# A change to a kernel

A Trainium2 kernel in Tile. Each change is traced through the code before it is run; then its result is given, and at the end why.

## The inputs

From the reference program:

~~~python
D_MODEL = 1024
BATCH = 1
SEQ = 256
DEPTH = 2
N_BRANCH = 4
HEAD_DIM = 64
BRANCH_WIDTH = D_MODEL // N_BRANCH
N_HEADS = BRANCH_WIDTH // HEAD_DIM
NORM_EPS = 1e-6
RW_DECAY_LORA = 64
RW_AAA_LORA = 64
RW_GATE_LORA = 128
RW_DECAY_SCALE = 0.606531
RW_LN_EPS = 64e-5
SB_BLOCK = 128
RET_CHUNK = 128
RET_GN_EPS = 1e-5
ROPE_BASE = 10000.0
CONV_WIDTH = 31
CONV_LN_EPS = 1e-5
D_FF = 2816
N_EXPERTS = 8
TOP_K = 2
D_FF_EXPERT = 1408
MOE_BLOCK = 256
RW_IN = 3 * BRANCH_WIDTH + RW_DECAY_LORA + RW_AAA_LORA + RW_GATE_LORA
SB_IN = 3 * BRANCH_WIDTH
RET_IN = 4 * BRANCH_WIDTH
CONV_IN = 2 * BRANCH_WIDTH
N_IN = RW_IN + SB_IN + RET_IN + CONV_IN
MIX_SPLITS = [RW_IN, RW_IN + SB_IN, RW_IN + SB_IN + RET_IN]
RW_SPLITS = [BRANCH_WIDTH, 2 * BRANCH_WIDTH, 3 * BRANCH_WIDTH,
             3 * BRANCH_WIDTH + RW_DECAY_LORA, 3 * BRANCH_WIDTH + RW_DECAY_LORA + RW_AAA_LORA]
RMS_EPS = 1e-6
ROPE_THETA = 500000.0
SSD_HEAD_DIM = 64
SSD_D_INNER = D_MODEL
SSD_GROUPS = 4
def setup_inputs(seed=0):
    out = dict(first_inputs(seed))
    for name, value in second_inputs(seed + 1).items():
        if name != "x":
            out[name + "_2"] = value
    return out
def setup_inputs(seed=0):
    import zlib
    import numpy as np
    out = dict(_drawn_inputs(seed))
    spreads = {}
    factors = {'rw_k_k': 3.319,
     'rw_ln_b': 8.0,
     'sb_q_norm': 2.706,
     'conv_b': 6.321,
     'conv_ln_b': 8.0,
     'even_conv_b_2': 6.727,
     'even_q_norm_2': 8.0,
     'even_k_norm_2': 8.0,
     'odd_norm_w_2': 6.285,
     'odd_q_norm_2': 8.0,
     'odd_k_norm_2': 8.0}
    for name, (base, spread) in spreads.items():
        noise = np.random.default_rng([zlib.crc32(name.encode()), seed]).standard_normal(out[name].shape)
        drawn = base * np.exp(spread * noise) if base else spread * noise
        out[name] = jnp.asarray(drawn.astype(out[name].dtype))
    for name, factor in factors.items():
        out[name] = (out[name] * factor).astype(out[name].dtype)
    return out
~~~

## The kernel

This version passes the check below. Parts that the changes do not touch are left out, as marked.

~~~python
import math
from contextlib import ExitStack
import numpy as np
import concourse.bacc as bacc
import concourse.bass as bass
import concourse.tile as tile
from concourse import mybir
from concourse.bass_utils import run_bass_kernel_spmd
F32 = mybir.dt.float32
F32R = mybir.dt.float32r
BF16 = mybir.dt.bfloat16
I32 = mybir.dt.int32
AF = mybir.ActivationFunctionType
ALU = mybir.AluOpType
AX = mybir.AxisListType
PSUM = bass.MemoryType.PSUM
T = 256
D = 1024
KT = 8
L = 2
NE = 8
FFT = 22
EFT = 11
NEG = -1.0e30
MR = 3
CONV_LAG = 2000
RW_SCALE = 0.606531
NEWTON = -0.703952253
SS_SCALE = 1.0 / (16.0 * -NEWTON ** 3)
def _const_tables():
# ... lines 31 to 44 left out
        same = i[:, None] // (2 * b) == i[None, :] // (2 * b)
# ... lines 46 to 68 left out
    c2 = {"pcos": tm(np.concatenate([co, co], 1)), "psin": tm(np.concatenate([-si, si], 1))}
    c3 = {"iota": np.broadcast_to(1000.0 + i[None, :], (128, 128)), "riota": np.broadcast_to(8.0 - np.arange(8)[None, :], (128, 8))}
    m = {}
    m["identb"] = np.eye(128)
# ... lines 73 to 105 left out
PE_ = {}
# ... lines 107 to 110 left out
    _n += _w
PE_N = _n
class _WS:
    def __init__(self, K, ap, w, spare=None):
        self.K, self.ap, self.w, self.i, self.spare = K, ap, w, 0, spare or {}
        self.raw, self.parts = [], []
        self.n_raw = self.n_parts = 0
    def ahead(self, n_raw, n_parts):
        K = self.K
        while self.n_raw < max(n_raw, n_parts):
            r = K.rawp.tile([128, 1024], F32, tag="raw", name=K.nm("raw"))
            K.nc.sync.dma_start(r, self.ap[self.n_raw])
            self.raw.append(r)
            self.n_raw += 1
        while self.n_parts < n_parts:
            if self.n_parts in self.spare:
                hi, lo = self.spare[self.n_parts]()
            else:
                hi = K.hlp.tile([128, 1024], F32R, tag="whi", name=K.nm("whi"))
                lo = K.hlp.tile([128, 1024], F32R, tag="wlo", name=K.nm("wlo"))
            K.split(self.raw.pop(0), hi, lo)
            self.parts.append((hi, lo))
            self.n_parts += 1
    def next(self):
        w, per = self.w, 1024 // self.w
        self.ahead(0, self.i // per + 1)
        hi, lo = self.parts[self.i // per]
        o = (self.i % per) * w
        self.i += 1
        return hi[:, o:o + w], lo[:, o:o + w]
def _bc(z, n):
    return z.unsqueeze(1).to_broadcast([z.shape[0], n, z.shape[-1]])
def _bc4(z, n):
    return z.unsqueeze(1).to_broadcast([z.shape[0], n, z.shape[1], z.shape[2]])
class _K:
    def __init__(self, tc, a, ctx, dbg=None):
        self.tc, self.nc, self.a, self.ctx, self.dbg = tc, tc.nc, a, ctx, dbg or {}
        nc = self.nc
        p = lambda name, **k: ctx.enter_context(tc.tile_pool(name=name, **k))
        self.cp = p("cp", bufs=1)
        self.xp = p("xp", bufs=1)
        self.rawp = p("rawp", bufs=4)
        self.hlp = p("hlp", bufs=3)
        self.pmm = p("pmm", bufs=3, space=PSUM)
        self.uid = 0
        self.clock, self.threads = 0.0, []
        self.held = {}
        self.x = self.xp.tile([128, 2, D], F32, name="x")
        self.ss = self.xp.tile([128, 2, 2], F32, name="ss")
        self.rs = self.xp.tile([128, 2, 2], F32, name="rs")
        xv = a["x"].rearrange("(t p) d -> p t d", t=2)
        nc.scalar.preload_act_table_set("exp_and_others")
        self.cst = self.cp.tile([128, C_N], F32, name="cst")
        for t in range(2):
            for q in range(2):
                s = slice(q * 512, q * 512 + 512)
                (nc.sync if q else nc.scalar).dma_start(self.x[:, t, s], xv[:, t, s])
            if t == 0:
                nc.sync.dma_start(self.cst[:, 0:128], a["cst"][:, 0:128])
        self.mb = self.cp.tile([128, M_N], BF16, name="mb")
        for t in range(2):
            for q in range(2):
                self.sumsq(t, q, self.mmt("sq").rearrange("p a b -> p (a b)"))
        self.masks_ready = False
    def ensure_masks(self, pool, tag):
        if not self.masks_ready:
            self.load_masks(self.mb, self.a["msk"], pool, tag)
            self.masks_ready = True
    def load_masks(self, dst, ap, pool, tag):
        n = dst.shape[-1]
        for o in range(0, n, 384):
            w = min(384, n - o)
            mt = pool.tile([128, 384], F32, tag=tag, bufs=2, name=self.nm("mt"))
            self.nc.gpsimd.dma_start(mt[:, :w], ap[:, o:o + w])
            self.nc.gpsimd.tensor_copy(dst[:, o:o + w], mt[:, :w])
    def nm(self, s):
        self.uid += 1
        return f"{s}_{self.uid}"
    def c(self, k):
        o, w = C_OFF[k]
        return self.cst[:, o:o + w]
    def m(self, k):
        o, w = M_OFF[k]
        return self.mb[:, o:o + w]
    def banks(self, ctx, **lanes):
        self.pmx = ctx.enter_context(self.tc.tile_pool(name=self.nm("pmx"), bufs=1, space=PSUM, reuse_waits="tile"))
        self.lanes, self.lane = lanes, "mx"
    def mx(self, name):
        return self.pmx.tile([128, 512], F32, tag=self.lane, bufs=self.lanes[self.lane], name=self.nm(name))
    def mx2(self, name):
        return self.mx(name).rearrange("p (f t) -> p f t", f=2)
    def mmt(self, name):
        return self.pmm.tile([128, 2, 256], F32, tag="mm", name=self.nm(name))
    def dump(self, key, t):
        if key in self.dbg:
            self.nc.gpsimd.dma_start(self.dbg[key], t)
    def split(self, src, hi, lo, scale=None):
        nc = self.nc
        if scale is None:
            return nc.scalar.activation(hi, src, AF.Copy), nc.vector.tensor_sub(lo, src, hi.bitcast(F32))
        else:
            nc.scalar.activation(hi, src, AF.Copy, scale=scale)
            nc.vector.scalar_tensor_tensor(lo, src, scale, hi.bitcast(F32), op0=ALU.mult, op1=ALU.subtract)
    def mm(self, out, lhsT, rhs, **kw):
        n = math.prod(rhs.shape[1:])
        rate = 4 if rhs.dtype == F32 or (rhs.dtype == F32R and n < 256) else 1
        self.clock += max(n, 64) * rate / 2400.0
        return self.nc.tensor.matmul(out, lhsT, rhs, **kw)
    def tr(self, out, z, ident=None):
        self.clock += 128 / 1200.0
        return self.nc.tensor.transpose(out, z, self.c("ident") if ident is None else ident)
    def mm3(self, out, lh, ll, rh, rl, start, stop):
        first = self.mm(out, lh, rh, start=start, stop=False)
        self.mm(out, lh, rl, start=False, stop=False)
        self.mm(out, ll, rh, start=False, stop=stop)
        return first
    def spawn(self, gen, lane="mx", wait=0.0):
        self.threads.append([gen, lane, self.clock + wait])
    def run(self, jobs):
        while True:
            for th in self.threads:
                if th[2] <= self.clock:
# ... lines 233 to 238 left out
                    break
            else:
                self.lane = "mx"
                w = next(jobs, self) if jobs is not None else True
# ... lines 243 to 248 left out
                else:
                    return
    def pool(self, units, k):
        lane, left = self.lane, 0
        def unit(u):
            nonlocal left
            yield from u
            left -= 1
# ... lines 257 to 263 left out
    def until(self, flag):
        while not flag():
            yield 0.3
    def gemm_f(self, ws, h, nk=KT):
        hh, hl = h
        ps = self.mmt("gf")
        for f in range(2):
            for k in range(nk):
                wh, wl = ws.next()
                self.mm3(ps[:, f, :], wh, wl, hh[:, k, :], hl[:, k, :], k == 0, k == nk - 1)
                yield
        return ps
    def gemm_t(self, ws, h, between=None, after=()):
        hh, hl = h
        many = isinstance(ws, list)
# ... lines 279 to 293 left out
    def overtake(self, key, ins):
        later = self.held.pop(key, None)
        if later is not None:
            self.tc.add_manual_dep(later.ins, ins.ins.name, mybir.DependencyInfo(
                mybir.DependencyClass.NoSync, mybir.DependencyReason.DATA), reason="issue order")
    def rsqrt(self, v, y, t):
        nc = self.nc
        yi = y.bitcast(I32)
        nc.vector.tensor_scalar(yi, v.bitcast(I32), -0.5, float(0x5F1FFFF9), op0=ALU.mult, op1=ALU.add)
        for c1, c0 in ((-0.703952253, 0.703952253 * 2.38924456), (-0.5, 1.5)):
            nc.vector.tensor_mul(t, v, y)
            nc.vector.scalar_tensor_tensor(t, t, c1, y, op0=ALU.mult, op1=ALU.mult)
            nc.vector.scalar_tensor_tensor(y, t, c0, y, op0=ALU.add, op1=ALU.mult)
        return y
    def sumsq(self, t, q, junk):
        self.nc.scalar.activation(junk, self.x[:, t, q * 512:q * 512 + 512], AF.Square, scale=SS_SCALE,
                                  accum_out=self.ss[:, t, q:q + 1])
    def inv_rms(self, t):
        nc = self.nc
        v, y, w = self.ss[:, t, 0:1], self.rs[:, t, 0:1], self.rs[:, t, 1:2]
        nc.vector.tensor_scalar(v, v, self.ss[:, t, 1:2], 1e-6 * D * SS_SCALE ** 2, op0=ALU.add, op1=ALU.add)
        nc.vector.tensor_scalar(y.bitcast(I32), v.bitcast(I32), -0.5, float(0x5F1FFFF9), op0=ALU.mult, op1=ALU.add)
        for c in (-2.38924456, -3.0 / NEWTON ** 2):
            nc.vector.tensor_scalar(w, y, v, y, op0=ALU.mult, op1=ALU.mult)
            nc.vector.scalar_tensor_tensor(y, w, c, y, op0=ALU.add, op1=ALU.mult)
        return y
    def norm_tiles(self):
        return tuple(self.xp.tile([128, KT, T], F32R, tag=n, name=self.nm(n)) for n in ("hh", "hl"))
    def gain_row(self, i, tile):
        (self.nc.scalar if i == 0 else self.nc.gpsimd).dma_start(tile, self.a["gains"][i:i + 1, :].to_broadcast([128, D]))
        return tile
    def norm_half(self, t, h, gain, xn):
# ... lines 326 to 342 left out
        return last
    def out_proj(self, ap, h, nk=KT, norm=True, out=None, skew=2, spare=()):
        nc = self.nc
        hh, hl = h
# ... lines 347 to 351 left out
            def products(t, k, w):
                s = slice(t * 128, t * 128 + 128)
                return self.mm3(ps[t], hh[k][:, s], hl[k][:, s], *w, k == 0, k == nk - 1)
            def finish(t):
                self.held["add"] = nc.vector.tensor_add(self.x[:, t, c], self.x[:, t, c], ps[t])
                if out is not None:
                    nc.sync.dma_start(out.rearrange("(t p) d -> p t d", t=2)[:, t, c], self.x[:, t, c])
                elif norm:
                    self.sumsq(t, q, ps[t])
# ... lines 361 to 375 left out
    def mix_layer(self, l):
        nc, tc = self.nc, self.tc
        with ExitStack() as ctx:
            p = lambda name, **k: ctx.enter_context(tc.tile_pool(name=self.nm(name), reuse_waits="tile", **k))
# ... lines 380 to 383 left out
            c1t = bp.tile([128, C1_N], F32, name="c1t")
            lora = bp.tile([128, 768], F32, name="lora")
            grow = self.gain_row(2 * l, gp.tile([128, D], F32, tag="gth", name=self.nm("grow")))
            par = bp.tile([128, P1_N], F32, name="par1")
# ... lines 388 to 395 left out
            hp = bp.tile([128, 96], F32, name="hp")
# ... lines 397 to 410 left out
            xn = gp.tile([128, 2, D], F32, tag="gth", name=self.nm("xn"))
            h = self.norm_tiles()
            brt = lambda tag: lp.tile([128, 2, 2, T], F32R, tag=tag, name=self.nm("br"))
            br, gth = [None] * 4, [None] * 4
            def jobs():
                last = self.norm_half(0, h, grow, xn)
                vret = bp.tile([128, 2, 256], F32, name="vret")
                vsb = bp.tile([128, 2, 256], F32, name="vsb")
                pr, sp = gp.tile([128, 2, D], F32R, tag="gth", name=self.nm("gth")), (lambda: (pr[:, 0], pr[:, 1]))
# ... lines 420 to 424 left out
                rk = lp.tile([128, 4, T], F32, tag="C", name="rk")
                vpg = bp.tile([128, 4, T], F32, name="vpg")
# ... lines 427 to 436 left out
                up = bp.tile([128, 2, T + 30], F32, name="up")
                nc.gpsimd.memset(up[:, :, 0:30], 0.0)
                ps = yield from self.gemm_f(wf, h)
                ua = lp.tile([128, 2, 256], F32, tag="E", name="ua")
                nc.scalar.activation(ua, ps, AF.Copy)
                ps = yield from self.gemm_f(wf, h)
                th = self.tp.tile([128, 2, 256], F32, tag="w0", name=self.nm("th"))
                nc.scalar.activation(th, ps, AF.Tanh, scale=0.5)
                nc.vector.scalar_tensor_tensor(up[:, :, 30:], th, 1.0, ua, op0=ALU.add, op1=ALU.mult)
                cy = self.conv(up, lp.tile([128, 2, T], F32, tag="E", name="cy"), dwh, g("cb"))
                wt = _WS(self, wi[20:24], 256)
                qk = lp.tile([128, 2, 2, 256], F32, tag="A", name="sbqk")
# ... lines 449 to 453 left out
                rq = lp.tile([128, 2, 2, 256], F32, tag="B", name="rq")
# ... lines 455 to 457 left out
                gs = bp.tile([128, 2, 256], F32, name="gs")
                th = self.tp.tile([128, 2, 256], F32, tag="w0", name=self.nm("th"))
# ... lines 460 to 463 left out
                for i in (3, 2, 1):
                    gth[i] = gp.tile([128, 2, D], F32, tag="gth", name=self.nm("gth")).rearrange(
# ... lines 466 to 471 left out
            def others(qk, vsb, vret, cy):
                yield from self.sbreak(l, qk, vsb, qg8, g("kg"), brt, br)
                yield from self.until(lambda: ret)
                yield from self.retention(l, ret[0][0], vret, ret[0][1], gnh, brt, br)
                yield from self.conv_norm(l, cy, clwh, clbh, brt, br)
            def merge():
                ws = _WS(self, self.a[f"w_merge_{l}"], 128)
                mg, mh, ml = gth[3], [], []
                for fp in range(4):
                    s = slice(2 * fp, 2 * fp + 2)
                    o = mg[:, s, :]
                    for i in (3, 2, 1, 0):
                        if i:
                            gt = gth[i][:, s, :]
                        else:
                            gt = self.tp.tile([128, 2, T], F32, tag=("hs", "hc")[fp % 2], name=self.nm("g0"))
# ... lines 488 to 493 left out
                    m = self.rp.tile([128, 2, 2, T], F32R, tag=("MB", "Tn", "Tt", "AR")[fp], name=self.nm("m"))
# ... lines 495 to 498 left out
                pair = lambda *t: lambda: [lp.tile([128, D], F32R, tag=n, name=self.nm("wx")) for n in t]
# ... lines 500 to 502 left out
    def headnorm(self, ps, n, pool, eps):
        nc = self.nc
        t2 = lambda tag, shape: pool.tile(shape, F32, tag=tag, name=self.nm(tag))
        H = [128, n, 64]
        ps = ps.rearrange("p (h e) -> p h e", e=64)
        bch = lambda z: z.unsqueeze(2).to_broadcast(H)
        m, v, y, t = (t2(k, [128, n]) for k in ("hm", "hv", "hy", "ht"))
        nc.vector.reduce_sum(m, ps, axis=AX.X)
# ... lines 511 to 520 left out
    def rwkv(self, l, rk, vpg, lora, g, a0h, kah, kac, brt, br):
        nc, rp = self.nc, self.rp
        mm = self.mm
# ... lines 524 to 526 left out
        t5 = lambda tag, shape: rp.tile(shape, F32, tag=tag, name=self.nm(tag))
        FT = [128, 2, T]
        CH = [128, 2, 2, 128]
# ... lines 530 to 536 left out
        ps = self.mx2("lw")
        for c in range(2):
            mm(ps[:, c, :], tw[:, c * 128:(c + 1) * 128], w2, start=True, stop=True)
        nc.scalar.activation(sg, ps, AF.Tanh, scale=0.5)
# ... lines 541 to 555 left out
        ps = self.mx2("aa")
# ... lines 557 to 560 left out
        ps = self.mx2("vt")
# ... lines 562 to 581 left out
        AR = t5("AR", [128, 2, 2, 2, 128])
# ... lines 583 to 587 left out
        MB = t5("MB", [128, 2, 4, 128])
# ... lines 589 to 613 left out
        ps = self.mx2("bon")
# ... lines 615 to 619 left out
        BK = t5("BK", [128, 2, 256])
        ps = self.mx2("bk")
# ... lines 622 to 626 left out
        W = t5("WG", [128, 2, 4, 64])
# ... lines 628 to 667 left out
        for c in range(2):
            G = t5("WG", [128, 4, 3, 128])
# ... lines 670 to 715 left out
            def turn(c, yn):
                ps = self.mx2("yT")
                for f in range(2):
                    self.tr(ps[:, f, 0:128], yn[:, f * 128:f * 128 + 128])
                    nc.scalar.activation(y[:, f, c * 128:c * 128 + 128], ps[:, f, 0:128], AF.Identity,
                                         scale=g("lnw")[:, f:f + 1], bias=g("lnb")[:, f:f + 1])
            def later(c, yn):
                turn(c, yn)
                yield 0.0
# ... lines 725 to 737 left out
    def sbreak(self, l, qk, vsb, qg8, kg, brt, br):
        nc, mm = self.nc, self.mm
        t5 = lambda tag, shape, **k: self.tp.tile(shape, F32, tag=tag, name=self.nm(tag), **k)
# ... lines 741 to 793 left out
    def retention(self, l, rq, vret, gs, gnh, brt, br):
        nc, mm = self.nc, self.mm
        t5 = lambda tag, shape, **k: self.tp.tile(shape, F32, tag=tag, name=self.nm(tag), **k)
# ... lines 797 to 809 left out
        def values(h, e):
            hs = slice(h * 64, h * 64 + 64)
            mm(o[:, 0, hs], e[:, 0:128], vret[:, 0, hs], start=h == 0, stop=True, **kw)
            mm(o[:, 1, hs], e[:, 128:256], vret[:, 0, hs], start=False, stop=False, **kw)
            mm(o[:, 1, hs], e[:, 256:384], vret[:, 1, hs], start=False, stop=True, **kw)
# ... lines 815 to 828 left out
        ps = self.mx2("rT")
# ... lines 830 to 837 left out
    def conv(self, up, y, dwh, cb):
        nc = self.nc
        for f in range(2):
            nc.gpsimd.tensor_scalar(y[:, f, :], up[:, f, 0:T], dwh[:, f * 31:f * 31 + 1], cb[:, f:f + 1],
                                    op0=ALU.mult, op1=ALU.add)
        with self.tc.high_priority(-CONV_LAG):
            for j in range(1, 31):
                for f in range(2):
                    nc.vector.scalar_tensor_tensor(y[:, f, :], up[:, f, j:j + T], dwh[:, f * 31 + j:f * 31 + j + 1], y[:, f, :],
                                                   op0=ALU.mult, op1=ALU.add)
        return y
    def conv_norm(self, l, y, clwh, clbh, brt, br):
        nc = self.nc
        t5 = lambda tag, shape, **k: self.tp.tile(shape, F32, tag=tag, name=self.nm(tag), **k)
        ps = self.mx2("cT")
        for t in range(2):
            for f in range(2):
                self.tr(ps[:, t, f * 128:f * 128 + 128], y[:, f, t * 128:t * 128 + 128])
        m, v, ry, rt = (t5(n, [128, 2]) for n in ("cm", "cv", "cr", "ct"))
        yn = t5("hc", [128, 2, 256])
        for t in range(2):
# ... lines 859 to 863 left out
        nc.vector.tensor_scalar(v, v, 1.0 / 256.0, 1e-5, op0=ALU.mult, op1=ALU.add)
        rs = self.rsqrt(v, ry, rt)
        for t in range(2):
            nc.vector.tensor_scalar(yn[:, t, :], ps[:, t, :], m[:, t:t + 1], rs[:, t:t + 1], op0=ALU.add, op1=ALU.mult)
        yield 3.5
        ps = self.mx2("cT2")
# ... lines 870 to 881 left out
    def ffn_layer(self, l):
        nc, tc = self.nc, self.tc
        with ExitStack() as ctx:
            p = lambda name, **k: ctx.enter_context(tc.tile_pool(name=self.nm(name), reuse_waits="tile", **k))
            self.banks(ctx, mx=5)
            fp, pad, lp, tp = p("fp", bufs=1), p("pad", bufs=1), p("lp", bufs=1), p("ft", bufs=2)
            gain = self.gain_row(2 * l + 1, fp.tile([128, D], F32, name="grow"))
            xn = fp.tile([128, 2, D], F32, name="xn")
            h = self.norm_tiles()
            pad.tile([128, 24 * 256], F32, name="pad")
            uh = lp.tile([128, FFT, T], F32R, name="uh")
            ul = lp.tile([128, FFT, T], F32R, name="ul")
            pair = lambda pool=fp: [pool.tile([128, D], F32R, tag="wx", bufs=4, name=self.nm("wx")) for n in range(2)]
            late = lambda: pair(lp)
            def jobs():
                last = self.norm_half(0, h, gain, xn)
                w13 = self.a["ffn_w13"]
                first = []
                for ps in (yield from self.gemm_t([_WS(self, w13[2 * i:2 * i + 2], 256, {1 - i: pair}) for i in range(2)], h,
                                                  lambda: self.norm_half(1, h, gain, xn), last)):
                    t = tp.tile([128, 2, 128], F32, tag="t", name=self.nm("t"))
                    nc.scalar.activation(t, ps[:, :, 0:128], AF.Silu)
                    nc.vector.tensor_mul(t, t, ps[:, :, 128:256])
                    first.append(t)
                ws = _WS(self, w13[4:], 128)
                for j in range(2, FFT):
                    ps = yield from self.gemm_f(ws, h)
                    if j == 2:
                        for i, t in enumerate(first):
                            pt = self.mx("ut")
                            for q in range(2):
                                self.tr(pt[:, q * 128:q * 128 + 128], t[:, q, :])
                            self.split(pt[:, 0:T], uh[:, i, :], ul[:, i, :])
                    t = tp.tile([128, T], F32, tag="t", name=self.nm("t"))
                    nc.scalar.activation(t, ps[:, 0, :], AF.Silu)
                    nc.vector.tensor_mul(t, t, ps[:, 1, :])
                    self.split(t, uh[:, j, :], ul[:, j, :])
                k = lambda z: [z[:, j, :] for j in range(FFT)]
                yield from self.out_proj(self.a["ffn_w2"], (k(uh), k(ul)), FFT, spare=(late, late))
            self.run(jobs())
    def moe_layer(self, l):
        nc, tc = self.nc, self.tc
        mm = self.mm
        with ExitStack() as ctx:
            p = lambda name, **k: ctx.enter_context(tc.tile_pool(name=self.nm(name), reuse_waits="tile", **k))
            self.banks(ctx, mx=5)
            mp = p("mp", bufs=1)
            self.ep, self.e2, self.lp = (p(n, bufs=1) for n in ("me", "me2", "lp"))
            t5 = lambda name, shape, dt=F32: mp.tile(shape, dt, name=self.nm(name))
            rt = t5("rt", [128, KT, NE])
            nc.gpsimd.dma_start(rt, self.a["router"].rearrange("p (k e) -> p k e", k=KT))
            io = t5("io", [128, C3_N])
            nc.gpsimd.dma_start(io, self.a["cst3"])
            riota = io[:, 128:136]
            self.ensure_masks(self.e2, "scr")
            grow = t5("grow", [128, D])
            self.gain_row(2 * l + 1, grow)
            full = self.ep.tile([128, KT, T], F32, tag="pa", name="hfull")
            hn = self.ep.tile([128, 2, D], F32, tag="Xh", bufs=2, name="hn")
            hth = self.xp.tile([128, 2, D], F32R, tag="hh", name=self.nm("hth"))
            htl = self.xp.tile([128, 2, D], F32R, tag="hl", name=self.nm("htl"))
            msk, posx, gw = t5("msk", [128, 2, NE], BF16), t5("posx", [128, 2, NE]), t5("gw", [128, 2, NE])
            def route(t, lg):
                c1 = lambda n: t5(n, [128, 1])
                cand, l2 = t5("cand", [128, NE]), t5("l2", [128, NE])
                ms, ohs = [], []
                for r in range(2):
                    m, best, oh = c1("m"), c1("best"), t5("oh", [128, NE])
                    nc.vector.reduce_max(m, lg, axis=AX.X)
                    nc.vector.scalar_tensor_tensor(cand, lg, m, riota, op0=ALU.is_equal, op1=ALU.mult)
                    nc.vector.reduce_max(best, cand, axis=AX.X)
                    nc.vector.tensor_scalar(oh, cand, best, None, op0=ALU.is_equal)
                    if r == 0:
                        nc.vector.scalar_tensor_tensor(l2, oh, NEG, lg, op0=ALU.mult, op1=ALU.add)
                        lg = l2
                    ms.append(m)
                    ohs.append(oh)
                nc.vector.tensor_add(msk[:, t, :], ohs[0], ohs[1])
                e2, g1, g2 = c1("e2"), c1("g1"), c1("g2")
                nc.scalar.activation(e2, ms[0], AF.Exp, scale=-1.0, bias=ms[1])
                nc.vector.tensor_scalar(g1, e2, 1.0, None, op0=ALU.add)
                nc.vector.reciprocal(g1, g1)
                nc.vector.tensor_mul(g2, e2, g1)
                nc.vector.tensor_scalar(gw[:, t, :], ohs[0], g1, None, op0=ALU.mult)
                nc.vector.scalar_tensor_tensor(gw[:, t, :], ohs[1], g2, gw[:, t, :], op0=ALU.mult, op1=ALU.add)
            for t in range(2):
                rs = self.inv_rms(t)
                lg = self.mx("lg")[:, 0:NE]
                for q in range(2):
                    c = slice(q * 512, q * 512 + 512)
# ... lines 972 to 979 left out
                        self.overtake(("mm", q), ti)
                    s = slice(t * 128, t * 128 + 128)
                    fi = nc.scalar.activation(full[:, 4 * q:4 * q + 4, s], ps, AF.Copy)
                    for k in range(4 * q, 4 * q + 4):
                        mm(lg, full[:, k, s], rt[:, k, :], start=k == 0, stop=k == KT - 1)
                route(t, lg)
            with tc.issue_after(fi.ins), tc.issue_after(xi.ins):
                for t in range(2):
                    self.split(hn[:, t], hth[:, t], htl[:, t])
            ps = self.mx("pos")
            mm(ps[:, 0:8], self.m("strict"), msk[:, 0, :], start=True, stop=True)
# ... lines 991 to 993 left out
            mm(ps[:, 16:24], self.m("onesb"), msk[:, 1, :], start=False, stop=True)
            nc.vector.scalar_tensor_tensor(posx, msk, 1000.0, ps[:, 0:16].rearrange("p (t e) -> p t e", t=2),
                                           op0=ALU.mult, op1=ALU.add)
            cmx, cmi = t5("cmx", [1, 1]), t5("cmi", [1, 1], I32)
            nc.vector.reduce_max(cmx, ps[0:1, 16:24], axis=AX.X)
            nc.vector.tensor_copy(cmi, cmx)
            _, (rv,) = nc.values_load_multi_w_load_instructions(cmi[0:1, 0:1], min_val=0, max_val=T,
                                                               skip_runtime_bounds_check_because="a count of at most 256 tokens")
            iota = io[:, 0:128]
            io2 = t5("io2", [128, 128])
            nc.vector.tensor_scalar(io2, iota, 128.0, None, op0=ALU.add)
            streams = lambda: (_WS(self, self.a[n], w) for n, w in (("moe_w13", 256), ("moe_w2", 512)))
            most = self.moe_pass(hth, htl, iota, posx, gw, *streams(), "", True)
            next(most)
            with tc.If(rv > 128):
                for _ in self.moe_pass(hth, htl, io2, posx, gw, *streams(), "o"):
                    pass
            for _ in most:
                pass
    def moe_pass(self, hth, htl, iota, posx, gw, w13, w2, own, norm=False):
        nc = self.nc
        mm = self.mm
        t5 = lambda tag, shape, dt=F32, pool=self.lp, **k: pool.tile(shape, dt, tag=tag, name=self.nm(tag), **k)
        P = t5(own + "pa", [128, 2, NE, 128], F32R, self.ep if norm else self.lp)
        PT = t5(own + "PT", [128, NE, T], F32R)
        gsl = t5(own + "gsl", [128, NE])
        X = {}
        def prepare(e):
            for e in (e, e + 1):
                ps = self.mx("pt")[:, 0:T]
                for t in range(2):
                    nc.vector.tensor_scalar(P[:, t, e, :], iota, posx[:, t, e:e + 1], None, op0=ALU.is_equal)
                    pw = t5("pw", [128, 128], bufs=4)
                    nc.vector.tensor_scalar(pw, iota, posx[:, t, e:e + 1], gw[:, t, e:e + 1], op0=ALU.is_equal, op1=ALU.mult)
                    self.tr(ps[:, t * 128:(t + 1) * 128], pw)
                scr = t5("scr", [128, T], F32, self.e2, bufs=2)
                nc.scalar.activation(scr, ps, AF.Copy, accum_out=gsl[:, e:e + 1])
                nc.vector.tensor_scalar(PT[:, e, :], ps, 0.0, None, op0=ALU.is_gt)
            e -= 1
            X[e // 2] = [t5(own + n, [128, KT, 256], F32R, q if norm else self.lp, bufs=2 if norm else 1)
                         for n, q in (("Xh", self.ep), ("Xl", self.e2))]
            for k in range(0, KT, 2):
                for src, dst in zip((hth, htl), X[e // 2]):
                    ps = self.mx2("xg")
                    for j in range(2):
                        for t in range(2):
                            mm(ps[:, j, :], src[:, t, (k + j) * 128:(k + j + 1) * 128],
                               P[:, t, e:e + 2, :].rearrange("p e j -> p (e j)"), start=t == 0, stop=t == 1)
                    nc.scalar.activation(dst[:, k:k + 2, :], ps, AF.Copy)
        def scatter(e, ys):
            for t in range(2):
                for q in range(2):
                    c = slice(q * 512, q * 512 + 512)
                    ps = self.mx("sc")
                    for n in range(2):
                        pt = PT[:, e + n, t * 128:t * 128 + 128]
                        mm(ps, pt, ys[n][0][:, c], start=n == 0, stop=False)
                        mm(ps, pt, ys[n][1][:, c], start=False, stop=n == 1)
                    add = nc.vector.tensor_add(self.x[:, t, c], self.x[:, t, c], ps)
                    if norm and e == NE - 2:
                        self.held["add"] = add
                    if norm and e == NE - 2:
                        self.sumsq(t, q, ps)
        prepare(0)
        yield
        ys, todo = [], None
        for e in range(NE):
            Xh, Xl = X[e // 2]
            es = slice((e % 2) * 128, (e % 2) * 128 + 128)
            uh = t5("uh", [128, EFT, 128], F32R, bufs=2)
            ul = t5("ul", [128, EFT, 128], F32R, bufs=2)
            def turn(u, j0, n):
                pt = self.mx("ut").rearrange("p (j t) -> p j t", j=4)
                for j in range(n):
                    self.tr(pt[:, j, :], u[:, j, :])
                self.split(pt[:, :n], uh[:, j0:j0 + n, :], ul[:, j0:j0 + n, :])
            late = None
            for j0 in range(0, EFT, 2):
                n = min(2, EFT - j0)
                ps = self.mmt("eg")
                for j in range(n):
                    for k in range(KT):
                        wh, wl = w13.next()
                        self.mm3(ps[:, j, :], Xh[:, k, es], Xl[:, k, es], wh, wl, k == 0, k == KT - 1)
                u = t5("u", [128, 2, 128], bufs=2)
                nc.scalar.activation(u[:, :n], ps[:, :n, 0:128], AF.Silu)
                nc.vector.tensor_mul(u[:, :n], u[:, :n], ps[:, :n, 128:256])
                if late:
                    turn(*late)
                late = (u, j0, n)
                if j0 == 0 and todo:
                    scatter(*todo)
                    todo = None
                if j0 == 4 and e % 2 and e + 1 < NE:
                    prepare(e + 1)
            yp = [self.mx("ye") for _ in range(2)]
            for k in range(EFT):
                if k == EFT - 4:
# ... lines 1092 to 1106 left out
    def qk_tables(self, bp, g, names, c2):
        nc = self.nc
        pc = c2[:, 0:32].rearrange("p (t e) -> p t e", t=2)
        ps = c2[:, 32:64].rearrange("p (t e) -> p t e", t=2)
        out = []
        for n in names:
            tb = bp.tile([128, 2, 2, 16], F32, name=self.nm("rtab"))
# ... lines 1114 to 1119 left out
    def qk_norm(self, ps, tab, tp):
        nc = self.nc
        pc, psn, gain = tab
        t5 = lambda tag, shape, **k: tp.tile(shape, F32, tag=tag, name=self.nm(tag), **k)
# ... lines 1124 to 1141 left out
    def qk_turn(self, z, dst):
        q, (_, _, gain) = z
        pt = self.mx2("qkT")
        for f in range(2):
            for t in range(2):
                self.tr(pt[:, f, t * 128:(t + 1) * 128], q[:, 4 * t + 2 * f:4 * t + 2 * f + 2, :])
        self.nc.scalar.activation(dst, pt, AF.Identity, scale=gain)
    def block2_pools(self, ctx):
        nc, tc = self.nc, self.tc
        p = lambda name, **k: ctx.enter_context(tc.tile_pool(name=self.nm(name), reuse_waits="tile", **k))
        bp, lp, tp = (p(n, bufs=1) for n in ("b2", "lp", "t2"))
        par = bp.tile([128, PE_N], F32, name="par2")
        nc.gpsimd.dma_start(par, self.a["par2"])
        c2 = bp.tile([128, C2_N], F32, name="c2")
        nc.gpsimd.dma_start(c2, self.a["cst2"])
        g = lambda k: par[:, PE_[k][0]:PE_[k][0] + PE_[k][1]]
        return bp, lp, tp, g, c2
    def even_layer(self):
        nc = self.nc
        mm = self.mm
        with ExitStack() as ctx:
            self.banks(ctx, mx=5)
            bp, lp, tp, g, c2 = self.block2_pools(ctx)
            t5 = lambda name, shape, dt=F32, **k: bp.tile(shape, dt, name=self.nm(name), **k)
            t6 = lambda tag, shape, **k: tp.tile(shape, F32, tag=tag, name=self.nm(tag), **k)
# ... lines 1167 to 1188 left out
            mixh, mixl = (lp.tile([128, 12, T], F32R, name=self.nm(n)) for n in ("mixh", "mixl"))
# ... lines 1190 to 1214 left out
            def turn(q):
                xst = st["xst"]
                for t in range(2):
                    ps = self.mx("xst")
                    for k in range(4):
                        self.tr(ps[:, k * 128:(k + 1) * 128], xs[:, 4 * q + k, t * 128:(t + 1) * 128])
                    nc.vector.tensor_mul(xst[:, t, q * 512:q * 512 + 512].rearrange("p (h e) -> p h e", e=64),
                                         ps.rearrange("p (h e) -> p h e", e=64),
                                         dtk[:, t, 8 * q:8 * q + 8].unsqueeze(2).to_broadcast([128, 8, 64]))
                    yield 0.2
# ... lines 1225 to 1234 left out
                    def values(hd, e):
                        j = hd % 4
                        s, f, hs = slice(64 * (j % 2), 64 * (j % 2) + 64), j // 2, slice(hd * 64, hd * 64 + 64)
                        mm(yp[s, f, :], xst[:, 0, hs], e[:, 0:256], start=True, stop=False)
                        mm(yp[s, f, 128:256], xst[:, 1, hs], e[:, 256:384], start=False, stop=True)
# ... lines 1240 to 1284 left out
            def later(z, dst, wait):
                yield wait
                self.qk_turn(z, dst)
            def jobs():
                last = self.norm_half(0, h, grow, xn)
                ws = _WS(self, we[0:1], 128)
                def heads(hf):
                    qT, kT, V = (lp.tile([128, 6, T] if n != "v" else [128, 2, 3, 256], F32, tag=n, bufs=2, name=self.nm(n))
# ... lines 1293 to 1308 left out
                def steps0():
                    ps = self.mmt("dt")[:, 0, :]
                    for k in range(KT):
                        wh, wl = ws.next()
                        self.mm3(ps, wh, wl, h[0][:, k, :], h[1][:, k, :], k == 0, k == KT - 1)
                        yield
                    nc.vector.tensor_scalar(dtT, ps[0:16, :], g("dtb")[0:16, :], None, op0=ALU.add)
                    nc.vector.tensor_scalar(zc, dtT, 40.0, None, op0=ALU.min)
                    nc.vector.tensor_sub(dtT, dtT, zc)
                    self.spawn(steps())
# ... lines 1319 to 1347 left out
                def final():
                    yield from self.until(lambda: "dil0" in st)
                    yield from scan()
                    yield from self.dilated(1, *qkv1, nd, gs, mixh, mixl, t6, st)
# ... lines 1352 to 1359 left out
            pair = lambda: [lp.tile([128, D], F32R, tag=n, bufs=2, name=self.nm("wx")) for n in "qk"]
# ... lines 1361 to 1377 left out
    def dilated(self, hf, qT, kT, V, nd, gs, mixh, mixl, t6, st):
        nc, mm = self.nc, self.mm
# ... lines 1380 to 1382 left out
        def unit(sl, q):
# ... lines 1384 to 1387 left out
            for b in range(q + 1):
                S = self.mx("s")
# ... lines 1390 to 1395 left out
            P = t6("P", [128, 768], bufs=2)[:, 0:384 * (q + 1)]
            self.softmax_parts(banks, 384, t6("mx", [128, 2], bufs=2), t6("den", [128, 2], bufs=2), P)
            yield 2.2 + 1.0 * q
            PT = t6("PT", [128, 768], bufs=2)[:, 0:384 * (q + 1)]
# ... lines 1400 to 1409 left out
        yield from self.pool([unit(sl, q) for sl in range(4) for q in range(2)], 2)
# ... lines 1411 to 1415 left out
    def odd_layer(self, out=None):
        nc, mm = self.nc, self.mm
        with ExitStack() as ctx:
            self.banks(ctx, mx=5)
            bp, lp, tp, g, c2 = self.block2_pools(ctx)
            t5 = lambda name, shape, dt=F32, **k: bp.tile(shape, dt, name=self.nm(name), **k)
            t6 = lambda tag, shape, **k: tp.tile(shape, F32, tag=tag, name=self.nm(tag), **k)
# ... lines 1423 to 1429 left out
            t5 = lambda name, shape, dt=F32, **k: lp.tile(shape, dt, name=self.nm(name), **k)
# ... lines 1431 to 1434 left out
            def attention(n, qT, kT, V):
                yield from self.until(lambda: n == 0 or n - 1 in st)
                op = self.mx2("mo")
                def unit(hd):
                    s, f = slice(64 * (hd % 2), 64 * (hd % 2) + 64), hd // 2
                    hs = slice(hd * 64, hd * 64 + 64)
                    S = self.mx("ms")
# ... lines 1442 to 1445 left out
                    P = t6("P", [128, 384], bufs=3)
# ... lines 1447 to 1454 left out
                    PT = t6("PT", [128, 384], bufs=3)
# ... lines 1456 to 1465 left out
            def later(z, dst, wait):
                yield wait
                self.qk_turn(z, dst)
            k = lambda z, a, b: [z[:, j, :] for j in range(a, b)]
            def jobs():
                last = self.norm_half(0, h, grow, xn)
                for n in range(4):
# ... lines 1473 to 1479 left out
                    V = t5("V", [128, 2, 256], bufs=2, tag="v")
# ... lines 1481 to 1496 left out
    def store(self, out):
        self.nc.sync.dma_start(out.rearrange("(t p) d -> p t d", t=2), self.x)
def _fm(v):
    return np.ascontiguousarray(np.asarray(v).reshape(-1, 128).T)
def _blocks(w, n, order="f"):
    k, c = w.shape
    b = w.reshape(k // 128, 128, c // n, n)
    b = b.transpose(1, 2, 0, 3) if order == "f" else b.transpose(1, 0, 2, 3)
    return np.ascontiguousarray(b.reshape(128, -1, min(1024, b[0].size)).transpose(1, 0, 2))
# ... lines 1506 to 1524 left out
        lo = np.zeros((128, 768), np.float32)
# ... lines 1526 to 1568 left out
NAMES = (
# ... lines 1570 to 1574 left out
def _body(K, out):
    K.mix_layer(0)
    K.ffn_layer(0)
    K.mix_layer(1)
    K.moe_layer(1)
    K.even_layer()
    K.odd_layer(out)
def kernel(**inputs):
    f = _pack({n: np.asarray(inputs[n]) for n in NAMES})
    nc = bacc.Bacc("TRN2", target_bir_lowering=False, num_devices=1)
    a = {n: nc.dram_tensor(f"in_{n}", v.shape, mybir.dt.from_np(v.dtype), kind="ExternalInput").ap() for n, v in f.items()}
    out = nc.dram_tensor("out_x", (T, D), F32, kind="ExternalOutput").ap()
    with tile.TileContext(nc, schedule_with_timeline_sim=True) as tc:
        with ExitStack() as ctx:
            _body(_K(tc, a, ctx), out)
    r = run_bass_kernel_spmd(nc, [{f"in_{n}": v for n, v in f.items()}], core_ids=[0])
    return np.asarray(r.results[0]["out_x"]).reshape(1, T, D)
~~~

## The check

Each version is built for the chip and then run in the instruction-level simulator with its race detector on. The run must end, and the outputs must be finite and agree with the reference within bounds. A version can fail by a data race, a semaphore race, a deadlock, NaN or inf, wrong values, a read of memory that it has not written, or a refusal by the build. The simulator fills memory that was never written with NaN and refuses most reads of bytes that still belong to an earlier tile. Tile gives a tile its slot at its first write; tiles of one tag take their slots in the order in which the code first writes them, while other ready work may be reordered; a deadlock over slots is found when the kernel is built. The race detector takes semaphore waits and drains, with what follows from them, as order. Queue order serves between TensorE's matmuls and transposes, except in the row-tile case below; on another engine it does not order a compute instruction's write after an earlier compute instruction's read, whatever the distance. It also counts as data races, when nothing orders them, two engines on one PSUM bank and 32-partition quadrant, reads included; two matmuls from different row tiles of one tiling mode into one bank and quadrant; and two Pool instructions in which different Q7 cores both read or both write the same 16 partitions, the cores being counted from each operand's start partition. A wait on an engine's compute instruction covers its earlier compute instructions. Most reads of SBUF or PSUM bytes last written under another tensor's name are refused, padding included.

## Change 1, to the kernel above

~~~diff
--- before.py
+++ after.py
@@ -111,14 +111,15 @@
     _n += _w
 PE_N = _n
 class _WS:
-    def __init__(self, K, ap, w, spare=None):
+    def __init__(self, K, ap, w, spare=None, pool=None):
         self.K, self.ap, self.w, self.i, self.spare = K, ap, w, 0, spare or {}
+        self.rawp, self.hlp = (pool, pool) if pool else (K.rawp, K.hlp)
         self.raw, self.parts = [], []
         self.n_raw = self.n_parts = 0
     def ahead(self, n_raw, n_parts):
         K = self.K
         while self.n_raw < max(n_raw, n_parts):
-            r = K.rawp.tile([128, 1024], F32, tag="raw", name=K.nm("raw"))
+            r = self.rawp.tile([128, 1024], F32, tag="raw", name=K.nm("raw"))
             K.nc.sync.dma_start(r, self.ap[self.n_raw])
             self.raw.append(r)
             self.n_raw += 1
@@ -126,8 +127,8 @@
             if self.n_parts in self.spare:
                 hi, lo = self.spare[self.n_parts]()
             else:
-                hi = K.hlp.tile([128, 1024], F32R, tag="whi", name=K.nm("whi"))
-                lo = K.hlp.tile([128, 1024], F32R, tag="wlo", name=K.nm("wlo"))
+                hi = self.hlp.tile([128, 1024], F32R, tag="whi", name=K.nm("whi"))
+                lo = self.hlp.tile([128, 1024], F32R, tag="wlo", name=K.nm("wlo"))
             K.split(self.raw.pop(0), hi, lo)
             self.parts.append((hi, lo))
             self.n_parts += 1
@@ -936,7 +937,7 @@
             self.ensure_masks(self.e2, "scr")
             grow = t5("grow", [128, D])
             self.gain_row(2 * l + 1, grow)
-            full = self.ep.tile([128, KT, T], F32, tag="pa", name="hfull")
+            full = self.ep.tile([128, KT, T], F32, tag="Xh", bufs=2, name="hfull")
             hn = self.ep.tile([128, 2, D], F32, tag="Xh", bufs=2, name="hn")
             hth = self.xp.tile([128, 2, D], F32R, tag="hh", name=self.nm("hth"))
             htl = self.xp.tile([128, 2, D], F32R, tag="hl", name=self.nm("htl"))
@@ -980,8 +981,8 @@
                         self.overtake(("mm", q), ti)
                     s = slice(t * 128, t * 128 + 128)
                     fi = nc.scalar.activation(full[:, 4 * q:4 * q + 4, s], ps, AF.Copy)
-                    for k in range(4 * q, 4 * q + 4):
-                        mm(lg, full[:, k, s], rt[:, k, :], start=k == 0, stop=k == KT - 1)
+                for k in range(KT):
+                    mm(lg, full[:, k, s], rt[:, k, :], start=k == 0, stop=k == KT - 1)
                 route(t, lg)
             with tc.issue_after(fi.ins), tc.issue_after(xi.ins):
                 for t in range(2):
@@ -1002,34 +1003,39 @@
             iota = io[:, 0:128]
             io2 = t5("io2", [128, 128])
             nc.vector.tensor_scalar(io2, iota, 128.0, None, op0=ALU.add)
-            streams = lambda: (_WS(self, self.a[n], w) for n, w in (("moe_w13", 256), ("moe_w2", 512)))
-            most = self.moe_pass(hth, htl, iota, posx, gw, *streams(), "", True)
+            streams = lambda pool: (_WS(self, self.a[n], w, pool=pool) for n, w in (("moe_w13", 256), ("moe_w2", 512)))
+            most = self.moe_pass(hth, htl, iota, posx, gw, *streams(None), "", True)
             next(most)
             with tc.If(rv > 128):
-                for _ in self.moe_pass(hth, htl, io2, posx, gw, *streams(), "o"):
+                for _ in self.moe_pass(hth, htl, io2, posx, gw, *streams(self.lp), "o"):
                     pass
             for _ in most:
                 pass
     def moe_pass(self, hth, htl, iota, posx, gw, w13, w2, own, norm=False):
-        nc = self.nc
+        nc, tc = self.nc, self.tc
         mm = self.mm
         t5 = lambda tag, shape, dt=F32, pool=self.lp, **k: pool.tile(shape, dt, tag=tag, name=self.nm(tag), **k)
-        P = t5(own + "pa", [128, 2, NE, 128], F32R, self.ep if norm else self.lp)
-        PT = t5(own + "PT", [128, NE, T], F32R)
+        Ps, PTs = {}, {}
         gsl = t5(own + "gsl", [128, NE])
         X = {}
-        def prepare(e):
-            for e in (e, e + 1):
+        def prepare(e, after=None):
+            e0 = e
+            P = Ps[e] = t5(own + "P", [128, 2, 2, 128], F32R, bufs=2 if norm else 1)
+            PT = PTs[e] = t5(own + "PT", [128, 2, T], F32R, bufs=2 if norm else 1)
+            for e in (e0, e0 + 1):
                 ps = self.mx("pt")[:, 0:T]
                 for t in range(2):
-                    nc.vector.tensor_scalar(P[:, t, e, :], iota, posx[:, t, e:e + 1], None, op0=ALU.is_equal)
+                    pi = nc.vector.tensor_scalar(P[:, t, e - e0, :], iota, posx[:, t, e:e + 1], None, op0=ALU.is_equal)
+                    if after:
+                        tc.add_manual_dep(pi.ins, after.ins.name, mybir.DependencyInfo(
+                            mybir.DependencyClass.NoSync, mybir.DependencyReason.DATA), reason="issue order")
                     pw = t5("pw", [128, 128], bufs=4)
                     nc.vector.tensor_scalar(pw, iota, posx[:, t, e:e + 1], gw[:, t, e:e + 1], op0=ALU.is_equal, op1=ALU.mult)
                     self.tr(ps[:, t * 128:(t + 1) * 128], pw)
                 scr = t5("scr", [128, T], F32, self.e2, bufs=2)
                 nc.scalar.activation(scr, ps, AF.Copy, accum_out=gsl[:, e:e + 1])
-                nc.vector.tensor_scalar(PT[:, e, :], ps, 0.0, None, op0=ALU.is_gt)
-            e -= 1
+                nc.vector.tensor_scalar(PT[:, e - e0, :], ps, 0.0, None, op0=ALU.is_gt)
+            e = e0
             X[e // 2] = [t5(own + n, [128, KT, 256], F32R, q if norm else self.lp, bufs=2 if norm else 1)
                          for n, q in (("Xh", self.ep), ("Xl", self.e2))]
             for k in range(0, KT, 2):
@@ -1038,7 +1044,7 @@
                     for j in range(2):
                         for t in range(2):
                             mm(ps[:, j, :], src[:, t, (k + j) * 128:(k + j + 1) * 128],
-                               P[:, t, e:e + 2, :].rearrange("p e j -> p (e j)"), start=t == 0, stop=t == 1)
+                               P[:, t].rearrange("p e j -> p (e j)"), start=t == 0, stop=t == 1)
                     nc.scalar.activation(dst[:, k:k + 2, :], ps, AF.Copy)
         def scatter(e, ys):
             for t in range(2):
@@ -1046,7 +1052,7 @@
                     c = slice(q * 512, q * 512 + 512)
                     ps = self.mx("sc")
                     for n in range(2):
-                        pt = PT[:, e + n, t * 128:t * 128 + 128]
+                        pt = PTs[e][:, n, t * 128:t * 128 + 128]
                         mm(ps, pt, ys[n][0][:, c], start=n == 0, stop=False)
                         mm(ps, pt, ys[n][1][:, c], start=False, stop=n == 1)
                     add = nc.vector.tensor_add(self.x[:, t, c], self.x[:, t, c], ps)
@@ -1055,6 +1061,8 @@
                     if norm and e == NE - 2:
                         self.sumsq(t, q, ps)
         prepare(0)
+        if norm:
+            w13.ahead(4, 3)
         yield
         ys, todo = [], None
         for e in range(NE):
@@ -1077,7 +1085,7 @@
                         self.mm3(ps[:, j, :], Xh[:, k, es], Xl[:, k, es], wh, wl, k == 0, k == KT - 1)
                 u = t5("u", [128, 2, 128], bufs=2)
                 nc.scalar.activation(u[:, :n], ps[:, :n, 0:128], AF.Silu)
-                nc.vector.tensor_mul(u[:, :n], u[:, :n], ps[:, :n, 128:256])
+                ui = nc.vector.tensor_mul(u[:, :n], u[:, :n], ps[:, :n, 128:256])
                 if late:
                     turn(*late)
                 late = (u, j0, n)
@@ -1085,7 +1093,7 @@
                     scatter(*todo)
                     todo = None
                 if j0 == 4 and e % 2 and e + 1 < NE:
-                    prepare(e + 1)
+                    prepare(e + 1, ui)
             yp = [self.mx("ye") for _ in range(2)]
             for k in range(EFT):
                 if k == EFT - 4:
~~~

### Trace

1. Hunks in order.
- `_WS.__init__`: new `pool` argument; `self.rawp`, `self.hlp` are that pool or `K.rawp` (bufs 4) and `K.hlp` (bufs 3).
- `ahead`: tags "raw", "whi", "wlo" are drawn from those pools.
- `full` moves from tag "pa" to tag "Xh" in `ep`, bufs=2, shared with `hn`.
- The router matmuls into `lg` move out of the `q` loop, k = 0..7 in one run.
- `streams(pool)`: the main pass keeps the global pools, the pass inside `tc.If` uses `self.lp` (bufs=1).
- `moe_pass`: `P` and `PT` become per-pair tiles in `lp`, [128,2,2,128] and [128,2,T], bufs 2 (main) or 1 ("o"); index `e - e0`; a NoSync edge from `pi` to `after`.
- The gather matmul reads `P[:, t]`; `scatter` reads `PTs[e][:, n, ...]`.
- `w13.ahead(4, 3)` runs before the `yield` in the main pass.
- `ui` names the VectorE multiply and is passed to `prepare(e + 1, ui)`.

2. Tag "Xh" in `ep`, two slots of 8 KiB. Do `full`, `hn` and `X[0][0]` fit in two slots? `full` ([128,8,256] fp32) and `hn` ([128,2,1024] fp32) take both. `full` is last read by `mm(lg, full[:, k, s], ...)` at t=1; `hn` is last read by `self.split(hn[:, t], hth[:, t], htl[:, t])`. `X[0][0]` is first written by the copy after the "xg" matmuls, which read `hth` and `P`, both downstream of those reads. A slot is free by then. `X[1][0]` takes the other, and `X[2][0]` needs only `X[0][0]`, last read at e=1. The writer of `hn` is in left-out lines 972 to 979.

3. Router group. `start=k == 0, stop=k == KT - 1` still spans k=0..7 for each t. The copy `full[:, 4 * q:4 * q + 4, s]` writes k 0..3 at q=0 and 4..7 at q=1, both before the loop. Every read has its writer under the name `hfull`.

4. Indices of `P` and `PT`. `prepare(0)` writes slices 0 and 1 for t=0,1; `prepare(6)` does the same with `posx[:, t, 6]` and `[7]`. `P[:, t]` flattened is [128,256], the shape of `ps[:, j, :]`. Operands and engines are those of the old lines: VectorE writes SBUF, with at most one PSUM input. `scatter` must be called with an even e; `norm and e == NE - 2` shows 6, and the assignment of `todo` is left out (lines 1092 to 1106).

5. Slots of "PT" in the main pass, bufs=2. `PTs[0]` is written before the yield. `PTs[2]` is written at e=1, j0=4, while `PTs[0]` awaits `scatter(0)`, which can only follow e=1, so e=2, j0=0. `PTs[4]` is written at e=3, j0=4, after `scatter(0)`. `PTs[6]` comes at e=5, after `scatter(2)` at e=4. Two live tiles at most, two slots. "P" is dead once its `prepare` ends.

6. Slots of "oPT" inside the `If`, bufs=1. The same order holds: `PTs[2]` is written at e=1, j0=4, while `PTs[0]` is read at e=2, j0=0. Does `scatter(0)` depend on that write? It needs `ys` of experts 0 and 1, which come from `X[0]`, `uh`, `ul` and `w2`. The blocked `is_gt` instructions hold their source banks: two "pt" tiles of lane "mx", which has 5 slots. Then follow 8 "xg" tiles; their copies into "oXh"/"oXl" (bufs=1) need `X[0]` released, which happens after e=1, j0=10. That pressure existed before: tiles of one tag are first written in code order, so `turn`'s "ut" tiles at j0=6, 8, 10 come after all "xg" tiles.

7. Run that lane by hand. "xg" 1..3 take the three free banks and hold them until `X[0]` is released. `X[0]` is last read by the "eg" matmuls of j0=10. "eg" has 3 slots, freed by the Silu and multiply into `u`, bufs=2. `u(4)` is turned at j0=6, after all "xg" tiles, so it stays held; `u(6)` takes the other slot once `turn(u(2))` at j0=4 has run. `u(8)` has no slot, so ps(8) stays held, and ps(10) takes another "mm" slot. The j0=10 matmuls run and `X[0]` is released. The "xg" tiles then cycle through three banks.

8. Rest of e=1 with two banks held by "pt". The "ut" tiles cycle through the three banks. `yp` takes two, leaving one for the last `turn`, whose place is in the left-out lines after `if k == EFT - 4:`. At e=2, j0=0 the "sc" tiles cycle, `scatter(0)` reads `PTs[0]`, the slot frees, the `is_gt` runs, and the "pt" banks return. Three banks suffice, since ready work may be reordered past a tile that awaits its slot. The suspicion closes on `self.banks(ctx, mx=5)`, with no bank to spare.

9. `w13.ahead(4, 3)`. Raw 0..3 fill the 4 slots of `rawp`; parts 0..2 fill all 3 "whi" and "wlo" slots of `hlp` and are read only after the `If`. The `If` is scheduled as one unit, so any draw on `hlp` inside it would block for ever. `streams(self.lp)` closes this: inside, "raw", "whi", "wlo" come from `lp`. With bufs=1, `next` calls `ahead(0, self.i // per + 1)`: DMA, split, four slices consumed, then the next block. `w13` and `w2` share that single slot in code order, and each block's readers precede the next write on the printed lines. A deeper `w2.ahead` in lines 1092 to 1106 cannot be seen.

10. Among other tags shared across the `If`: "pw" and "scr" of `prepare(0)` are consumed before it; "uh", "ul", "u" are first used inside. The main "P", "PT", `gsl` and `X[0]` have their own tags without the "o".

11. Manual edge. `pi` is queued after `ui` on VectorE. `ui` at j0=4 is traced earlier and reads nothing that `prepare` makes, so no cycle forms. It is NoSync and removes no wait; `pi` and `ui` touch different tiles.

12. Space per partition. Removed: "pa" 8, "PT" 8, "opa" 8, "oPT" 8 = 32 KiB. Added: "P" 2×2, "PT" 2×2, "oP" 2, "oPT" 2, and 3×4 for the streams = 24 KiB. The total falls by 8 KiB.

13. Weighing. No certain fault shows on the printed lines. All new accesses are tile accesses with a writer under the same name, and Tile places the waits. The riskiest new access is the write of `PTs[2]` into the single "oPT" slot, which pins two PSUM banks until `scatter(0)`; `mx=5` leaves three banks, enough by step 8. Next is the one-slot weight stream, which depends on unseen lines. Should either fail, the build would report a deadlock. The forecast is a pass, with deadlock as the main alternative.

Verdict before the run: it passes the check (chance of passing: 62 in 100).

### Result

The version passed the check.

## Why change 1 passed

A near version deadlocked:

~~~text
DeadlockException: Deadlock detected!
Tile raw_1286_8675 (needed by I-8594, BassTileConditionalBlock from kernel.py::1008) is waiting for a slot of tag 'raw' of pool 'rawp' (bufs=4); only 1 of that tag's slots is held (by raw_1257_8584), but this control-flow block can't start until as many are free as its body uses.
If the tiles on a line above must be live at the same time, raise bufs= for their tag or give some of them another tag.
  line 1592, in kernel: with tile.TileContext(nc, schedule_with_timeline_sim=True) as tc:
~~~

From that version to this one (the hunks that bear on the fault; 5 others are left out):

~~~diff
--- before.py
+++ after.py
@@ -112,6 +112,7 @@
 PE_N = _n
 class _WS:
-    def __init__(self, K, ap, w, spare=None):
+    def __init__(self, K, ap, w, spare=None, pool=None):
         self.K, self.ap, self.w, self.i, self.spare = K, ap, w, 0, spare or {}
+        self.rawp, self.hlp = (pool, pool) if pool else (K.rawp, K.hlp)
         self.raw, self.parts = [], []
         self.n_raw = self.n_parts = 0
@@ -119,5 +120,5 @@
         K = self.K
         while self.n_raw < max(n_raw, n_parts):
-            r = K.rawp.tile([128, 1024], F32, tag="raw", name=K.nm("raw"))
+            r = self.rawp.tile([128, 1024], F32, tag="raw", name=K.nm("raw"))
             K.nc.sync.dma_start(r, self.ap[self.n_raw])
             self.raw.append(r)
@@ -127,6 +128,6 @@
                 hi, lo = self.spare[self.n_parts]()
             else:
-                hi = K.hlp.tile([128, 1024], F32R, tag="whi", name=K.nm("whi"))
-                lo = K.hlp.tile([128, 1024], F32R, tag="wlo", name=K.nm("wlo"))
+                hi = self.hlp.tile([128, 1024], F32R, tag="whi", name=K.nm("whi"))
+                lo = self.hlp.tile([128, 1024], F32R, tag="wlo", name=K.nm("wlo"))
             K.split(self.raw.pop(0), hi, lo)
             self.parts.append((hi, lo))
@@ -1003,9 +1004,9 @@
             io2 = t5("io2", [128, 128])
             nc.vector.tensor_scalar(io2, iota, 128.0, None, op0=ALU.add)
-            streams = lambda: (_WS(self, self.a[n], w) for n, w in (("moe_w13", 256), ("moe_w2", 512)))
-            most = self.moe_pass(hth, htl, iota, posx, gw, *streams(), "", True)
+            streams = lambda pool: (_WS(self, self.a[n], w, pool=pool) for n, w in (("moe_w13", 256), ("moe_w2", 512)))
+            most = self.moe_pass(hth, htl, iota, posx, gw, *streams(None), "", True)
             next(most)
             with tc.If(rv > 128):
-                for _ in self.moe_pass(hth, htl, io2, posx, gw, *streams(), "o"):
+                for _ in self.moe_pass(hth, htl, io2, posx, gw, *streams(self.lp), "o"):
                     pass
             for _ in most:
@@ -1060,5 +1063,5 @@
         prepare(0)
         if norm:
-            w13.ahead(3, 2)
+            w13.ahead(4, 3)
         yield
         ys, todo = [], None
~~~

The riskiest place is `w13.ahead` before the `yield`, which leaves weight tiles live across `tc.If(rv > 128)`. The deciding rule comes from the message: a control-flow block "can't start until as many are free as its body uses".

The near version ran `w13.ahead(3, 2)`: three "raw" tiles loaded and two split, so one stayed unread until the main pass resumed after the `If`. That matches "only 1 of that tag's slots is held (by raw_1257_8584)". Both of its passes used `streams()` and drew from `K.rawp` (bufs=4). By the message, the body uses more slots than the 3 that were free, that is all 4, so the block waited for a slot that is released only after the block. Tile found this while building, so no program existed.

This version holds more across the `If`: `w13.ahead(4, 3)` keeps 1 "raw" slot and all 3 "whi" and 3 "wlo" slots. It holds because `*streams(self.lp)` with `self.rawp, self.hlp = (pool, pool) if pool else (K.rawp, K.hlp)` sends the body's three tags to `lp`, so the body takes nothing from `rawp` or `hlp`.

The original kernel shared these pools safely because its printed code loaded no weights before the `yield`. The run does not show whether `rv > 128` was taken. A chip run: not run.

The trace in hindsight. The forecast was right. Step 9 decided it by naming `streams(self.lp)` as the line that closes the deadlock. It argued from `hlp` being full; the message shows a stricter rule, under which one held "raw" slot of 4 already blocks the `If`.

One count in step 9 is too wide: four slices per block holds for `w13` (`w` = 256), while `w2` (`w` = 512) takes two. 

Steps 2, 4, 5, 6, 8 and 9 rested partly on left-out lines: the writer of `hn`, the assignment of `todo`, the last `turn` and the draws on `w2`. The build settles the slot doubts: the single "oPT" slot under `mx=5` and the one-slot stream in `lp` do not deadlock, and the pools fit.

To carry over. When a prefetch is added before a `tc.If` and its tiles are read only after it, list each pool tag held across the block and check whether the body draws on that tag. One held slot can block the build even when other slots of the tag are free.
